# A change to a kernel

A Trainium2 kernel in raw Bass. Each change is traced through the code before it is run; then its result is given, and at the end why.

## The inputs

From the reference program:

~~~python
D_MODEL = 1024
BATCH = 1
SEQ = 1024
DEPTH = 1
N_MIXERS = 2
N_ATTN_LAYERS = (DEPTH + N_MIXERS - 1) // N_MIXERS
N_CONV_LAYERS = DEPTH // N_MIXERS
HEAD_DIM = 64
N_Q_HEADS = D_MODEL // HEAD_DIM
N_KV_HEADS = 4
GQA_GROUP = N_Q_HEADS // N_KV_HEADS
WINDOW = 128
Q_DIM = N_Q_HEADS * HEAD_DIM
KV_DIM = N_KV_HEADS * HEAD_DIM
QKV_DIM = Q_DIM + 2 * KV_DIM
NUM_BUCKETS = 32
MAX_EXACT = NUM_BUCKETS // 2
MAX_DISTANCE = 128
CONV_CHANNELS = D_MODEL
CONV_WIDTH = 31
N_EXPERTS = 32
TOP_K = 4
D_EXPERT = D_MODEL
SWIGLU_LIMIT = 7.0
SWIGLU_ALPHA = 1.702
EXPERT_BLOCK = 128
NORM_EPS = 1e-5
NEG_INF = -1e30
kernel_name = "hybrid_swa_conformer_moe_adaln"
_drawn_inputs = setup_inputs
def setup_inputs(seed: int = 0) -> dict:
    key = jax.random.key(seed)
    ks = jax.random.split(key, 32)
    D, E, F = D_MODEL, N_EXPERTS, D_EXPERT
    nrm = lambda k, shape, s: jax.random.normal(k, shape, jnp.float32) * s
    return {
        "x": nrm(ks[0], (BATCH, SEQ, D), 1.0),
        "c": nrm(ks[1], (BATCH, D), 1.0),
        "w_mod": nrm(ks[2], (DEPTH, D, 6 * D), 0.5 * D ** -0.5),
        "b_mod": nrm(ks[3], (DEPTH, 6 * D), 0.02),
        "norm_mix_g": 1.0 + nrm(ks[4], (DEPTH, D), 0.02),
        "norm_ffn_g": 1.0 + nrm(ks[5], (DEPTH, D), 0.02),
        "attn_w_qkv": nrm(ks[6], (N_ATTN_LAYERS, D, QKV_DIM), D ** -0.5),
        "attn_b_qkv": nrm(ks[7], (N_ATTN_LAYERS, QKV_DIM), 0.02),
        "attn_w_o": nrm(ks[8], (N_ATTN_LAYERS, Q_DIM, D), Q_DIM ** -0.5),
        "attn_b_o": nrm(ks[9], (N_ATTN_LAYERS, D), 0.02),
        "attn_sinks": nrm(ks[10], (N_ATTN_LAYERS, N_Q_HEADS), 0.5),
        "rel_bias_table": nrm(ks[11], (NUM_BUCKETS, N_Q_HEADS), 0.5),
        "conv_w_in": nrm(ks[12], (N_CONV_LAYERS, D, 2 * CONV_CHANNELS), D ** -0.5),
        "conv_b_in": nrm(ks[13], (N_CONV_LAYERS, 2 * CONV_CHANNELS), 0.02),
        "conv_w_dw": nrm(ks[14], (N_CONV_LAYERS, CONV_WIDTH, CONV_CHANNELS), CONV_WIDTH ** -0.5),
        "conv_b_dw": nrm(ks[15], (N_CONV_LAYERS, CONV_CHANNELS), 0.02),
        "conv_ln_g": 1.0 + nrm(ks[16], (N_CONV_LAYERS, CONV_CHANNELS), 0.02),
        "conv_ln_b": nrm(ks[17], (N_CONV_LAYERS, CONV_CHANNELS), 0.02),
        "conv_w_out": nrm(ks[18], (N_CONV_LAYERS, CONV_CHANNELS, D), CONV_CHANNELS ** -0.5),
        "conv_b_out": nrm(ks[19], (N_CONV_LAYERS, D), 0.02),
        "router_w": nrm(ks[20], (DEPTH, D, E), D ** -0.5),
        "router_b": nrm(ks[21], (DEPTH, E), 0.01),
        "moe_w_in": nrm(ks[22], (DEPTH, E, D, 2 * F), D ** -0.5),
        "moe_b_in": nrm(ks[23], (DEPTH, E, 2 * F), 0.02),
        "moe_w_out": nrm(ks[24], (DEPTH, E, F, D), F ** -0.5),
        "moe_b_out": nrm(ks[25], (DEPTH, E, D), 0.02),
        "final_norm_g": 1.0 + nrm(ks[26], (D,), 0.02),
    }
def setup_inputs(seed=0):
    import zlib
    import numpy as np
    out = dict(_drawn_inputs(seed))
    spreads = {}
    factors = {'norm_mix_g': 8.0,
     'norm_ffn_g': 3.404,
     'attn_b_qkv': 6.055,
     'attn_b_o': 5.728,
     'attn_sinks': 59.876,
     'router_b': 21.902,
     'moe_b_in': 8.0,
     'moe_b_out': 41.676,
     'final_norm_g': 7.717}
    for name, (base, spread) in spreads.items():
        noise = np.random.default_rng([zlib.crc32(name.encode()), seed]).standard_normal(out[name].shape)
        drawn = base * np.exp(spread * noise) if base else spread * noise
        out[name] = __import__('jax').numpy.asarray(drawn.astype(out[name].dtype))
    for name, factor in factors.items():
        out[name] = (out[name] * factor).astype(out[name].dtype)
    return out
~~~

## The kernel

This version passes the check below. Parts that the changes do not touch are left out, as marked.

~~~python
import numpy as np
import concourse.bass as bass
from concourse import mybir
from contextlib import ExitStack
P = 128
D = 1024
SEQ = 1024
KT = D // P
TT = SEQ // P
HD = 64
NQ, NKV, GRP = 16, 4, 4
QKV = 1536
# ... lines 13 to 19 left out
RROW = 3 * P
# ... lines 21 to 27 left out
PIECE = 4096
NPIECE = 6
# ... lines 30 to 32 left out
MCOLS = 512
NMOD = 6 * D // MCOLS
V_BMOD, V_GMIX, V_GFFN, V_BQKV, V_BO, V_N = 0, 48, 56, 64, 76, 84
# ... lines 36 to 41 left out
def program(nc, x, c, w_mod, vecs, w_qkv, w_o, sinks, rel_table, router_w, router_b,
# ... lines 43 to 50 left out
    with ctx:
        def sb(name, shape, dt=f32):
            return ctx.enter_context(nc.sbuf_tensor(name, shape, dt))
        def sem(name):
            return ctx.enter_context(nc.semaphore(name))
        bias_rows_d = nc.dram_tensor("bias_rows_d", [NQ, P, RROW], f32).ap()
# ... lines 57 to 61 left out
        ring = sb("ring", [P, NPIECE * PIECE])
        xr = sb("xr", [P, TT, D])
        U = sb("U", [P, 18432])
        def piece(p):
            return ring[:, p * PIECE:(p + 1) * PIECE]
        wq = ring[:, 0:2 * PIECE].rearrange("p (k n) -> p k n", k=KT)
        wkv = piece(2).rearrange("p (k n) -> p k n", k=KT)
        hT = ring[:, 3 * PIECE:5 * PIECE].rearrange("p (k n) -> p k n", k=KT)
        attnT = hT
        wo = wq
        late = 2 * PIECE
        scores = ring[:, late:late + 2048].rearrange("p (b h n) -> p b h n", b=2, h=GRP)
        heads = ring[:, late + 2048:late + 2560].rearrange("p (b n) -> p b n", b=2)
        gated = ring[:, late + 2560:late + 3072]
        junk2 = ring[:, late + 3072:late + 3584].bitcast(mybir.dt.bfloat16)
        mask = ring[:, late + 3584:late + 3648].rearrange("p (t e) -> p t e", t=2)
        ids_f = ring[:, late + 3648:late + 3840]
        macc = ring[:, late + 3840:late + 4096].rearrange("p (t e) -> p t e", t=TT)
        probsT = ring[:, 5 * PIECE:5 * PIECE + 2048].rearrange("p (b n) -> p b n", b=2)
        gmB = ring[:, 5 * PIECE + 2048:5 * PIECE + 3072]
        gboB = ring[:, 5 * PIECE + 3072:6 * PIECE]
# ... lines 83 to 85 left out
        stages = [U[:, 0:PIECE], U[:, PIECE:2 * PIECE], piece(5), piece(3)]
        stage_of = [0, 1, 2, 3, 0, 1, 2, 0, 1, 2, 0, 1]
        mod_sum = U[:, 15872:16896].rearrange("p (b n) -> p b n", b=2)
        qT = U[:, 0:8192].rearrange("p (h m n) -> p h m n", h=2, m=KT)
        kT = U[:, 8192:12288].rearrange("p (g n) -> p g n", g=NKV)
# ... lines 91 to 101 stand in the diff
        xT = U[:, 6144:8192].rearrange("p (k n) -> p k n", k=KT)
        actT = U[:, 0:2048].rearrange("p (k n) -> p k n", k=KT)
        yT = U[:, 2048:4096].rearrange("p (k n) -> p k n", k=KT)
        ysb = U[:, 8192:10240].rearrange("p (b n) -> p b n", b=2)
# ... lines 106 to 130 left out
        col = [U[0:E, 18208 + n:18209 + n] for n in range(16)]
        keycol, rankcol, wcol, bcol, ovcol, nbcol, ostcol, endcol, incol, thrcol, ovrcol, tabcol, slotcol = col[0:13]
# ... lines 133 to 142 left out
        yg = ring[:, 0:NYG * TOPK * D].rearrange("p (b j n) -> p b j n", b=NYG, j=TOPK)
        outb = ring[:, 16384:18432].rearrange("p (b n) -> p b n", b=2)
        junk3 = ring[:, 18432:19456]
        ident = sb("ident", [P, P])
        ones = sb("ones", [P, P])
# ... lines 148 to 152 left out
        modT = sb("modT", [P, 48])
        cT = sb("cT", [P, KT])
        cS = sb("cS", [P, KT])
        cA = sb("cA", [P, KT])
        Am = sb("Am", [P, KT])
# ... lines 158 to 160 left out
        table = sb("table", [NBUCKET, NQ])
        sinkB = sb("sinkB", [P, NQ])
        nsink = sb("nsink", [P, NQ])
        ss = sb("ss", [P, 3 * TT + 2])
# ... lines 165 to 167 left out
        rstd = sb("rstd", [P, 3 * TT + 2])
# ... lines 169 to 199 left out
        def bank(b, n=1):
            return ps[:, 512 * b:512 * (b + n)]
        s_c = sem("c_loaded"); s_vec = sem("vecs_loaded")
        s_x = [sem(f"x_loaded{t}") for t in range(TT)]
        s_small = sem("bias_inputs_loaded"); s_bv = sem("v_bias_and_sinks_loaded"); s_router = sem("router_loaded")
        s_mod = [sem(f"mod_piece_loaded{b}") for b in range(4)]
        s_msum = sem("mod_summed"); s_modmm = sem("mod_product"); s_modT = sem("modT_ready")
        s_wkv = sem("wkv_loaded"); s_wq = sem("wq_loaded"); s_const = sem("constants_ready"); s_p = sem("pool_chain")
        s_v = sem("dve_chain"); s_a = sem("act_chain")
# ... lines 209 to 215 stand in the diff
        s_qkv = sem("qkv_product"); s_qa = sem("qkv_by_act"); s_qv = sem("qkv_by_dve"); s_kd = sem("k_doubled")
        s_wo = [sem(f"wo_loaded{z}") for z in range(2)]
        s_sc = sem("scores_product"); s_sadd = sem("scores_biased"); s_nm = sem("negmax_ready")
# ... lines 219 to 221 left out
        s_rec = sem("denominators_ready"); s_gt = sem("gated_ready"); s_dg = sem("diag_ready"); s_bc = sem("broadcast_product"); s_gB = sem("gates_broadcast"); s_xb = sem("x_plus_bias")
# ... lines 223 to 243 left out
        s_og = sem("overflow_rows_gathered"); s_ox = sem("overflow_rows_transposed"); s_oxT = sem("overflow_xT_ready")
        s_omm = sem("overflow_product"); s_ogr = sem("overflow_glu_ready"); s_osg = sem("overflow_sigmoid_ready")
        s_oact = sem("overflow_act_ready"); s_ome = sem("overflow_down_evacuated"); s_oyt = sem("overflow_y_transposed")
# ... lines 247 to 257 stand in the diff
            else:
                eng.wait_ge(s_qa, by_act.index(n) + 1)
        def o_start(t):
# ... lines 261 to 286 left out
        def _(sp):
# ... lines 288 to 290 left out
            def load_mod(n):
                earlier = [m for m in range(n) if stage_of[m] == stage_of[n]]
                if earlier:
                    sp.wait_ge(s_msum, earlier[-1] + 1)
                sp.dma_start(stages[stage_of[n]].rearrange("p (t n) -> p t n", t=KT), mod_v[n])\
# ... lines 296 to 325 stand in the diff
            for h in range(NQ):
                g, r = h // GRP, h % GRP
                place = g * GRP + (r % 2) * 2 + r // 2
                src = bass.AP(tensor=bias_rows_d.tensor, offset=h * P * RROW + P - 1, ap=[[RROW - 1, P], [1, 2 * P]])
                sp.dma_start(relT[:, place, :], src).then_inc(s_T, 16)
            wo_v = w_o.rearrange("(k p) n -> p k n", p=P)
            for z in range(2):
                sp.wait_ge(s_qkv, len(groups) + (z + 1) * KT)
# ... lines 334 to 337 left out
            def store_x1(t):
                sp.wait_ge(s_x1, 2 * t + 2)
                sp.dma_start(acc_d[t * P:(t + 1) * P, :], xr[:, t, :]).then_inc(s_x1d, 16)
            sp.wait_ge(s_x1, 2)
            for b in range(2):
                sp.dma_start(acc_d[SEQ + b * P:SEQ + (b + 1) * P, :], xr[:, 0, :]).then_inc(s_x1d, 16)
# ... lines 344 to 356 left out
            for r in range(E):
                e = sp.value_load(experts[:, r:r + 1], min_val=0, max_val=E - 1)
                for p in range(NPIECE):
                    if r:
                        sp.wait_ge(s_mm, (r - 1) * 16 + steps_to[p])
                    elif p == 1:
# ... lines 363 to 365 left out
            for t in range(TT):
                sp.dma_start(xr[:, t, :], acc_d[t * P:(t + 1) * P, :]).then_inc(s_x[t], 16)
            for t in range(TT):
                sp.wait_ge(s_ob, t + 1)
                sp.dma_start(out[t * P:(t + 1) * P, :], xr[:, t, :]).then_inc(s_st[t % 2], 16)
# ... lines 371 to 375 left out
            with sp.If(n_more >= 1):
# ... lines 377 to 384 left out
                for t in range(TT):
                    sp.dma_start(xr[:, t, :], acc_d[t * P:(t + 1) * P, :]).then_inc(s_x[t], 16)
# ... lines 387 to 392 left out
        def _(pool):
            pc = [0]
            def link(ins):
                pc[0] += 1
                ins.then_inc(s_p, 1)
# ... lines 398 to 403 stand in the diff
                               base=0, pattern=[[-1, P]], channel_multiplier=1)
            pool.affine_select(out=tri[:, :], in_=ones[:, :], compare_op=ALU.is_gt, fill=0.0,
                               base=0, pattern=[[1, P]], channel_multiplier=-1)
# ... lines 407 to 409 left out
            def rstd_of(first, n):
                link(pool.tensor_scalar(var[:, first:first + n], ss[:, first:first + n], 1.0 / D, EPS, ALU.mult, ALU.add))
                return pool.tensor_tensor(out=rstd[:, first:first + n], in0=var[:, first:first + n],
                                          in1=mhalf[:, 0:n], op=ALU.pow)
# ... lines 414 to 419 stand in the diff
            for n in range(TT):
                pool.wait_ge(s_sq2, n + 1)
                rstd_of(TT + n, 1).then_inc(s_rstd2, 1)
# ... lines 423 to 469 left out
            link(pool.tensor_scalar(var[0:n, at:at + 1], ss[0:n, at:at + 1], ss[0:n, at + 1:at + 2], EPS, ALU.add, ALU.add))
            pool.tensor_tensor(out=rstd[0:n, at:at + 1], in0=var[0:n, at:at + 1], in1=mhalf[0:n, 0:1], op=ALU.pow)\
# ... lines 472 to 524 left out
        def _(act):
# ... lines 526 to 530 left out
            act.dma_start(table[:, :], rel_table).then_inc(s_small, 16)
            act.dma_start(bucketR, bucket_rows).then_inc(s_small, 16)
            act.dma_start(fillR, window_fill).then_inc(s_small, 16)
            act.wait_ge(s_c, 16)
# ... lines 535 to 559 stand in the diff
                if kind == "k":
                    for z in range(2):
                        part = slice(64 * z, 64 * z + 64)
                        last = act.activation(kT[part, 2 * m + z, h * 512:h * 512 + 512], bank(n % 4)[part, :], ACT.Identity,
                                              bias=vecT[part, V_BQKV + 8 + m:V_BQKV + 9 + m])
                else:
                    if m == 0:
# ... lines 567 to 572 stand in the diff
                act.wait_ge(s_ptr, u + 1)
                if u >= 2:
                    act.wait_ge(s_pv, u - 1)
                src = bank(4).rearrange("p (h k n) -> p h k n", h=2, k=2)
                dst = probsT[:, u % 2, 0:512].rearrange("p (h k n) -> p h k n", h=2, k=2)
                lo_k = 0 if u // NKV else 1
                act.activation(dst[:, :, lo_k:, :], src[:, :, lo_k:, :], ACT.Copy).then_inc(s_pta, 1)
            def heads_evacuate(u):
                b, g = u // NKV, u % NKV
                act.wait_ge(s_ot, u + 1)
                act.activation(attnT[:, 2 * g:2 * g + 2, b * P:(b + 1) * P],
                               bank(6)[:, 0:256].rearrange("p (m n) -> p m n", m=2), ACT.Copy).then_inc(s_at, 1)
            def exps(u):
                z = 0 if u // NKV else P
                act.wait_ge(s_nm, u + 1)
                for r in range(GRP):
                    act.activation(scores[:, u % 2, r, z:], scores[:, u % 2, r, z:], ACT.Exp,
                                   bias=negm[:, u % 2, r:r + 1], accum_out=rs[:, u % 2, r:r + 1])
                act.activation(es[:, u % 2, :], dsk[:, u % 2, :], ACT.Exp).then_inc(s_exp, 1)
            def squares2(t):
# ... lines 593 to 595 left out
                act.activation(junk2, xr[:, t, :], ACT.Square, accum_out=ss[:, TT + t:TT + t + 1]).then_inc(s_sq2, 1)
            def h2_evacuate(t, h):
# ... lines 598 to 600 left out
                for k in range(4 * h, 4 * h + 4):
                    last = act.activation(h2T[:, t % 2, k, :], bank(2)[:, (k % 4) * P:(k % 4 + 1) * P], ACT.Identity,
                                          scale=Af[:, k:k + 1], bias=modT[:, 24 + k:25 + k])
                last.then_inc(s_h2a, 1)
            exps(0)
            for u in range(STEPS):
# ... lines 607 to 612 left out
                if u - 1 in q_late:
                    m, z = q_late[u - 1]
                    act.wait_ge(s_qkv, len(groups) + u)
                    act.activation(qT[:, 1, m, z * 256:z * 256 + 256], bank(7)[:, 0:256], ACT.Identity, scale=0.125,
                                   bias=bq8[:, m:m + 1])\
# ... lines 618 to 624 left out
            def rows_evacuate(r, q):
# ... lines 626 to 628 left out
                for k in range(q * each, (q + 1) * each):
                    at = k % each * (512 // each)
                    last = act.activation(xT[:, k, 0:n], bank(4 + q % 2)[:, at:at + n], ACT.Identity,
                                          scale=Af[:, k:k + 1], bias=modT[:, 24 + k:25 + k])
                last.then_inc(s_xT, 1)
            def final_squares(t):
                act.wait_ge(s_x[t], 32)
                if t:
                    act.wait_ge(s_sq3, t)
                act.activation(junk5, xr[:, t, :], ACT.Square, accum_out=ss[:, 16 + t:17 + t]).then_inc(s_sq3, 1)
            def slot(r):
                n = WIDTHS[r]
                for j in range(8):
                    act.wait_ge(s_gr, r * 8 + j + 1)
                    act.activation(sbuf_[:, j % 2, 0:n], gbuf[:, j % 2, 0:n], ACT.Sigmoid, scale=1.702)\
# ... lines 644 to 649 left out
                for m in range(8):
# ... lines 651 to 653 left out
                    act.activation(yT[:, m, 0:n], bank(m % 4)[:, 0:n], ACT.Identity, scale=modT[:, 40 + m:41 + m],
                                   bias=biasT[:, 16 + m, r:r + 1]).then_inc(s_me, 1)
# ... lines 656 to 665 left out
            for h in range(2):
                half = slice(h * 512, h * 512 + 512)
                act.wait_ge(s_ye, y_done[E - 1] + h + 1)
                act.activation(junk5[0:n, half], ysb[0:n, 0, half], ACT.Square, scale=D ** -0.5,
                               accum_out=ss[0:n, 3 * TT + h:3 * TT + h + 1]).then_inc(s_lsq, 1)
            act.wait_ge(s_over, 1)
            n_more = act.value_load(n_over, min_val=0, max_val=NOVER)
            with act.If(n_more >= 1):
                with act.Fori(0, NOVER) as i:
                    with act.If(i < n_more):
                        act.wait_ge(s_ox, i * 1 + 1)
                        for k in range(KT):
                            last = act.activation(xT[:, k, 0:P], bank(4 + k // 4)[:, k % 4 * P:(k % 4 + 1) * P], ACT.Identity,
                                                  scale=Af[:, k:k + 1], bias=modT[:, 24 + k:25 + k])
                        last.then_inc(s_oxT, 1)
                        for j in range(8):
                            act.wait_ge(s_ogr, i * 8 + j + 1)
                            act.activation(sbuf_[:, j % 2, 0:P], gbuf[:, j % 2, 0:P], ACT.Sigmoid, scale=1.702).then_inc(s_osg, 1)
                        for m in range(8):
                            act.wait_ge(s_omm, i * 16 + 8 + m + 1)
                            act.activation(yT[:, m, 0:P], bank(m % 4)[:, 0:P], ACT.Identity, scale=modT[:, 40 + m:41 + m],
                                           bias=bias_now[:, 16 + m:17 + m]).then_inc(s_ome, 1)
                for t in range(TT):
# ... lines 689 to 691 left out
                    act.activation(junk3, xr[:, t, :], ACT.Square, accum_out=ss[:, 16 + t:17 + t]).then_inc(s_sq3, 1)
        @block.vector
        def _(dve):
# ... lines 695 to 697 left out
                ins.then_inc(s_v, 1)
                dve.wait_ge(s_v, vc[0])
            dve.wait_ge(s_cs, 1)
# ... lines 701 to 706 stand in the diff
                dve.tensor_scalar(p_e[quarter, :], p_f[quarter, :], float(j * E), None, ALU.subtract)
            link(dve.tensor_copy(e_f[:, :], e_i))
            link(dve.tensor_copy(token_f[:, :], tok_i[:, :]))
            dve.tensor_scalar(token_f[:, :], token_f[:, :], 1.0, None, ALU.add)
# ... lines 711 to 716 stand in the diff
                                  in1=vecT[:, 4 * n:4 * n + 4], op=ALU.add).then_inc(s_modT, 1)
                dve.wait_ge(s_modT, n + 1)
            def mod_sum_of(n):
                b = stage_of[n]
                dve.wait_ge(s_mod[b], 16 * (stage_of[:n].count(b) + 1))
                if n >= 2:
                    dve.wait_ge(s_modmm, n - 1)
                w = stages[b].rearrange("p (t n) -> p t n", t=KT)
                link(dve.tensor_scalar(mod_sum[:, n % 2, :], w[:, 0, :], cA[:, 0:1], None, ALU.mult))
                for t in range(1, KT):
                    ins = dve.scalar_tensor_tensor(out=mod_sum[:, n % 2, :], in0=w[:, t, :], scalar=cA[:, t:t + 1],
                                                   in1=mod_sum[:, n % 2, :], op0=ALU.mult, op1=ALU.add)
                    if t < KT - 1:
# ... lines 730 to 754 stand in the diff
            for n, (kind, t, _) in enumerate(groups):
                if kind == "v":
# ... lines 757 to 762 stand in the diff
                        mod_sum_of(piece_n + 2)
# ... lines 764 to 775 stand in the diff
            dve.wait_ge(s_T, NQ * 16)
            def scores_in(u):
                b, g = u // NKV, u % NKV
# ... lines 779 to 784 left out
                dve.tensor_tensor(out=s, in0=src, in1=relT[:, g * GRP:(g + 1) * GRP, z:], op=ALU.add).then_inc(s_sadd, 1)
# ... lines 786 to 791 left out
            def probs_out(u):
# ... lines 793 to 799 left out
                link(dve.tensor_tensor(out=den[:, u % 2, :], in0=rs[:, u % 2, :], in1=es[:, u % 2, :], op=ALU.add))
                dve.reciprocal(rec[:, u % 2, :], den[:, u % 2, :]).then_inc(s_rec, 1)
            def heads_out(u):
# ... lines 803 to 808 left out
                by = rec[:, u % 2, :].rearrange("p (a r o) -> p a r o", a=2, o=1).to_broadcast([P, 2, 2, HD])
                dve.tensor_tensor(out=dst, in0=src, in1=by, op=ALU.mult).then_inc(s_o, 1)
            def residual(t, h):
# ... lines 812 to 816 left out
                dve.tensor_tensor(out=xr[:, t, cols], in0=xr[:, t, cols], in1=gated, op=ALU.add).then_inc(s_x1, 1)
            def norm2(t):
# ... lines 819 to 822 left out
                dve.tensor_scalar(xn2[:, t % 2, :], xr[:, t, :], rstd[:, TT + t:TT + t + 1], None, ALU.mult)\
                    .then_inc(s_xn2, 1)
            def choose(t):
# ... lines 826 to 828 left out
                link(dve.tensor_tensor(out=lg[:, :], in0=bank(3)[:, 0:E], in1=brB[:, :], op=ALU.add))
# ... lines 830 to 833 left out
                link(dve.tensor_tensor(out=onehot,
                                       in0=here.rearrange("p (j o) -> p j o", o=1).to_broadcast([P, TOPK, E]),
                                       in1=e_f[:, :].rearrange("p (o e) -> p o e", o=1).to_broadcast([P, TOPK, E]),
                                       op=ALU.is_equal))
                dve.tensor_reduce(out=mask[:, t % 2, :], in_=onehot.rearrange("p j e -> p e j"), axis=AX.X,
                                  op=ALU.add).then_inc(s_mask, 1)
                dve.wait_ge(s_mask, t + 1)
                if t:
                    dve.tensor_tensor(out=macc[:, t, :], in0=macc[:, t - 1, :], in1=mask[:, t % 2, :], op=ALU.add).then_inc(s_macc, 1)
# ... lines 843 to 848 left out
            def places(t):
                here = destf[:, t * TOPK:(t + 1) * TOPK]
                dve.wait_ge(s_rank, t + 1)
                link(dve.tensor_tensor(out=ohp[:, :, :], in0=onehot,
                                       in1=bank(3)[:, 0:E].rearrange("p (o e) -> p o e", o=1).to_broadcast([P, TOPK, E]),
                                       op=ALU.mult))
                link(dve.tensor_reduce(out=here, in_=ohp[:, :, :], axis=AX.X, op=ALU.add))
# ... lines 856 to 858 left out
            def add_list(t):
                dve.wait_ge(s_list, t + 1)
                src = bank(3)[:, 288:288 + IDS]
                if t:
                    ins = dve.tensor_tensor(out=ids_f, in0=src, in1=ids_f, op=ALU.add)
# ... lines 864 to 889 left out
            link(dve.scalar_tensor_tensor(out=junk4, in0=keyrow, scalar=keycol4, in1=ones[:, 0:E], op0=ALU.is_gt, op1=ALU.mult,
                                          accum_out=rankcol4))
# ... lines 892 to 900 left out
            for b, rows in ((0, P), (1, IDS - P)):
                link(dve.tensor_scalar(spare[:, b:b + 1], p_f[:, :], float(SEQ + 1 + b * P), None, ALU.add))
                link(dve.tensor_scalar(no_row[0:rows, b, :], bank(6)[0:rows, 32 * b:32 * b + 32], 0.0, spare[0:rows, b:b + 1],
                                       ALU.is_equal, ALU.mult))
                dve.scalar_tensor_tensor(out=sum_rows[0:rows, b, :], in0=no_row[0:rows, b, :], scalar=-1.0,
                                         in1=bank(6)[0:rows, 32 * b:32 * b + 32], op0=ALU.add, op1=ALU.add)
            link(dve.scalar_tensor_tensor(out=junk, in0=perm, scalar=1.0, in1=row_w[0:E, :], op0=ALU.mult, op1=ALU.mult,
                                          accum_out=wcol))
            dve.scalar_tensor_tensor(out=junk, in0=perm, scalar=1.0, in1=row_iota[0:E, 0:E], op0=ALU.mult, op1=ALU.mult,
                                     accum_out=slotcol)
            link(dve.scalar_tensor_tensor(out=destf[:, :], in0=eidx, scalar=float(SEQ), in1=destf[:, :], op0=ALU.mult, op1=ALU.add))
            link(dve.tensor_scalar(ovcol, cnt_col, wcol, 0.0, ALU.subtract, ALU.max))
            link(dve.tensor_scalar(nbcol, ovcol, 0.0, None, ALU.is_gt))
            for over in range(P, SEQ, P):
                ins = dve.scalar_tensor_tensor(out=nbcol, in0=ovcol, scalar=float(over), in1=nbcol, op0=ALU.is_gt, op1=ALU.add)
# ... lines 916 to 928 left out
            dve.tensor_scalar(dg[:, 2, :], ident[0:E, 0:E], ovrcol, None, ALU.mult).then_inc(s_dgs, 1)
# ... lines 930 to 954 left out
            def rows_gate(r):
                dve.wait_ge(s_gg, gathers[r + 1] * 16)
                for b, rows in blocks(r):
                    last = dve.scalar_tensor_tensor(out=junk_e[0:rows, b, :], in0=e_f[0:rows, :], scalar=rows3[0:rows, 0, r:r + 1],
                                                    in1=slot_gates[0:rows, b, :], op0=ALU.is_equal, op1=ALU.mult,
                                                    accum_out=gate[0:rows, b:b + 1])
                last.then_inc(s_gate, 1)
                dve.wait_ge(s_gate, r + 1)
            def rows_out(r, rounds):
                dve.wait_ge(s_sg_in, gathers[r + 1] * 16)
                for q, (b, h) in enumerate(y_rounds(r)):
# ... lines 966 to 970 left out
                    dve.scalar_tensor_tensor(out=half, in0=bank((4 if b else 6) + h)[0:rows, :], scalar=gate[0:rows, b:b + 1],
                                             in1=half, op0=ALU.mult, op1=ALU.add).then_inc(s_ye, 1)
            def slot(r):
                n = WIDTHS[r]
                def up(j):
                    dve.wait_ge(s_mm, r * 16 + j + 1)
                    dve.tensor_scalar(gbuf[:, j % 2, 0:n], bank(j % 4)[:, 0:n], biasT[:, j, r:r + 1], 7.0,
                                      ALU.add, ALU.min).then_inc(s_gr, 1)
                    dve.tensor_scalar(lbuf[j % 3][:, 0:n], bank(j % 4)[:, 256:256 + n], biasT[:, 8 + j, r:r + 1], -6.0,
                                      ALU.add, ALU.max).then_inc(s_je, 1)
# ... lines 981 to 994 left out
            def output_places():
                dve.tensor_copy(dest, destf[:, :])
                link(dve.tensor_tensor(out=oh_all[:, :, :],
                                       in0=eidx.rearrange("p (t o) -> p t o", o=1).to_broadcast([P, TT * TOPK, E]),
                                       in1=e_f[:, :].rearrange("p (o e) -> p o e", o=1).to_broadcast([P, TT * TOPK, E]),
# ... lines 1000 to 1002 left out
                link(dve.tensor_tensor(out=oh_val[:, :, :], in0=oh_all[:, :, :],
                                       in1=flat.rearrange("p (n o) -> p n o", o=1).to_broadcast([P, TT * TOPK, E]), op=ALU.mult))
                link(dve.tensor_reduce(out=all_gates, in_=oh_val.rearrange("p (t j) e -> p t e j", j=TOPK), axis=AX.X, op=ALU.add))
                dve.engine_nop().then_inc(s_yd, 1)
                for v in range(1, 3):
                    link(dve.tensor_tensor(out=oh_val[:, :, :], in0=oh_all[:, :, :],
                                           in1=rows3[:, v, :].rearrange("p (o e) -> p o e", o=1).to_broadcast([P, TT * TOPK, E]),
                                           op=ALU.mult))
                    link(dve.tensor_reduce(out=ysum[:, v, :], in_=oh_val[:, :, :], axis=AX.X, op=ALU.add))
                link(dve.tensor_tensor(out=inside, in0=destf[:, :], in1=ysum[:, 1, :], op=ALU.is_ge))
                dve.tensor_tensor(out=flat_o, in0=flat, in1=inside, op=ALU.mult)
                link(dve.tensor_tensor(out=ydf, in0=destf[:, :], in1=ysum[:, 2, :], op=ALU.add))
# ... lines 1015 to 1021 left out
            for t in range(TT):
                dve.wait_ge(s_rstd3, t + 1)
                dve.scalar_tensor_tensor(out=xr[:, t, :], in0=xr[:, t, :], scalar=rstd[:, 16 + t:17 + t],
# ... lines 1025 to 1030 left out
            dve.scalar_tensor_tensor(out=xg[0:n, 0, :], in0=ysb[0:n, 0, :], scalar=rstd[0:n, 3 * TT:3 * TT + 1], in1=fgB[0:n, :],
                                     op0=ALU.mult, op1=ALU.mult).then_inc(s_lob, 1)
            s_done = s_dg
# ... lines 1034 to 1038 left out
            def finish(t):
# ... lines 1040 to 1042 left out
                dve.scalar_tensor_tensor(out=outb[:, t % 2, :], in0=xr[:, t, :], scalar=rstd[:, 16 + t:17 + t],
# ... lines 1044 to 1046 left out
            with dve.If(n_more >= 1):
                with dve.Fori(0, NOVER) as i:
                    with dve.If(i < n_more):
# ... lines 1050 to 1052 left out
                        for j in range(8):
                            dve.wait_ge(s_omm, i * 16 + j + 1)
                            dve.tensor_scalar(gbuf[:, j % 2, 0:P], bank(j % 4)[:, 0:P], bias_now[:, j:j + 1], 7.0,
                                              ALU.add, ALU.min).then_inc(s_ogr, 1)
                            dve.tensor_scalar(lbuf[j % 3][:, 0:P], bank(j % 4)[:, 256:256 + P], bias_now[:, 8 + j:9 + j], -6.0,
                                              ALU.add, ALU.max)
# ... lines 1059 to 1067 left out
                for t in range(TT + 1):
                    if t < TT:
                        dve.wait_ge(s_x[t], 48)
                        dve.wait_ge(s_yg[t % NYG], 64 * (t // NYG + 1))
                        for j in range(TOPK):
                            ins = dve.scalar_tensor_tensor(out=xr[:, t, :], in0=yg[:, t % NYG, j, :],
                                                           scalar=gates_o[:, t, j:j + 1], in1=xr[:, t, :],
                                                           op0=ALU.mult, op1=ALU.add)
# ... lines 1076 to 1082 left out
        def _(pe):
            pe.wait_ge(s_const, 1)
            pe.wait_ge(s_vec, 16)
            pe.transpose(bank(6)[:, 0:V_N], vecr[:, :], ident[0:V_N, 0:V_N]).then_inc(s_vT, 1)
            def mod_products(n):
                if n == 0:
                    pe.wait_ge(s_vecT, 1)
                elif n >= 2:
                    pe.wait_ge(s_modT, n - 1)
                pe.wait_ge(s_msum, n + 1)
                for q in range(4):
# ... lines 1094 to 1121 stand in the diff
                                         start=(k == 0), stop=(k == KT - 1))
                    else:
                        w = wq if kind == "q" else wkv
# ... lines 1125 to 1137 stand in the diff
                    pe.wait_ge(s_sadd, u)
                for place in range(GRP):
                    r = head_at(place)
                    part = slice(64 * (r % 2), 64 * (r % 2) + 64)
# ... lines 1142 to 1146 left out
            def probs_transpose(u):
# ... lines 1148 to 1151 left out
                for place in range(GRP):
                    for kb in range(0 if u // NKV else 1, 2):
                        last = pe.transpose(bank(4, 2)[:, (place * 2 + kb) * P:(place * 2 + kb + 1) * P],
                                            scores[:, u % 2, place, kb * P:(kb + 1) * P], ident[:, :])
# ... lines 1156 to 1170 left out
            def heads_transpose(u):
                pe.wait_ge(s_o, u + 1)
                for z in range(2):
                    last = pe.transpose(bank(6)[:, z * P:(z + 1) * P], heads[:, u % 2, z * P:(z + 1) * P], ident[:, :])
                last.then_inc(s_ot, 1)
            pe.wait_ge(s_qa, len(by_act))
            pe.wait_ge(s_qv, len(by_dve))
# ... lines 1178 to 1193 left out
            def q_product(m, z):
                pe.wait_ge(s_qa, len(by_act) + 2 * m + z)
                for k in range(KT):
                    last = pe.matmul(bank(7)[:, 0:256], wq[:, k, m * P:(m + 1) * P], hT[:, k, 512 + z * 256:768 + z * 256],
                                     start=(k == 0), stop=(k == KT - 1))
                last.then_inc(s_qkv, 1)
            def xn2_transpose(t, h):
# ... lines 1201 to 1203 left out
                for k in range(4):
                    last = pe.transpose(bank(2)[:, k * P:(k + 1) * P],
                                        xn2[:, t % 2, (4 * h + k) * P:(4 * h + k + 1) * P], ident[:, :])
# ... lines 1207 to 1218 left out
            def ranks(t):
                pe.wait_ge(s_mask, t + 1)
                last = pe.matmul(bank(3)[:, 0:E], tri[:, :], mask[:, t % 2, :], start=True, stop=(t == 0))
                if t:
                    last = pe.matmul(bank(3)[:, 0:E], ones[:, :], macc[:, t - 1, :], start=False, stop=True)
# ... lines 1224 to 1252 left out
            pe.matmul(bank(2)[:, 256:256 + E], ones[:, :], macc[:, TT - 1, :], start=True, stop=True)
            for j in range(TOPK):
                last = pe.matmul(bank(2)[j * E:(j + 1) * E, 288:289], macc[:, TT - 1, :], ones[:, 0:1], start=True, stop=True)
# ... lines 1256 to 1264 left out
            pe.matmul(bank(3)[0:1, 161:162], nbcol, ones[0:E, 0:1], start=True, stop=True).then_inc(s_ost, 1)
            pe.wait_ge(s_dgs, 1)
            pe.matmul(bank(3)[:, 192:288], ones[0:E, :], dg.rearrange("p v e -> p (v e)"), start=True, stop=True).then_inc(s_rows, 1)
            pe.wait_ge(s_tab, 1)
            pe.matmul(bank(2)[0:1, 0:64], slotcol, member, start=True, stop=True)
            pe.matmul(bank(2)[0:1, 64:128], ones[0:E, 0:1], places_o, start=True, stop=True).then_inc(s_tabp, 1)
# ... lines 1271 to 1439 left out
~~~

## The check

Each version is built for the chip and then run in the instruction-level simulator with its race detector on. The run must end, and the outputs must be finite and agree with the reference within bounds. A version can fail by a data race, a semaphore race, a deadlock, NaN or inf, wrong values, a read of memory that it has not written, or a refusal by the build. The simulator fills memory that was never written with NaN and refuses most reads of bytes that still belong to an earlier tile.

## Change 1, to the kernel above

~~~diff
--- before.py
+++ after.py
@@ -91,11 +91,12 @@
         vv = U[:, 12288:14336].rearrange("p (t n) -> p t n", t=TT)
         relT = U[:, 14336:18432].rearrange("p (h n) -> p h n", h=NQ)
         junk1 = U[:, 8192:9216]
-        xn1 = ring[:, 0:2 * PIECE].rearrange("p (b n) -> p b n", b=TT)
+        cpad = U[:, 16896:17152].rearrange("p (t n) -> p t n", t=KT)
+        scale_x = U[:, 17408:18432].rearrange("p (t n) -> p t n", t=TT)
         rowsR = U[0:NQ, 14336:14720]
         bucketR = U[0:NBUCKET, 14720:15104]
         fillR = U[0:NQ, 15104:15488]
-        diag = ring[:, late + 2560:late + 2816].rearrange("p (b n) -> p b n", b=2)
+        diag = ring[:, late:late + 2048].rearrange("p (b n) -> p b n", b=2 * KT)
         xn2 = U[:, 0:2048].rearrange("p (b n) -> p b n", b=2)
         h2T = U[:, 2048:4096].rearrange("p (b k n) -> p b k n", b=2, k=KT)
         xg = U[:, 4096:6144].rearrange("p (b n) -> p b n", b=2)
@@ -209,7 +210,7 @@
         s_pl = sem("place_row_ready"); s_cs = sem("sigmoid_c"); s_ca = sem("silu_c")
         s_vT = sem("vecs_transposed"); s_vecT = sem("vecT_ready")
         s_sq = sem("squares_done"); s_rstd = sem("rstd_ready")
-        s_xn = sem("xn_ready"); s_xt = sem("x_transposed"); s_hta = sem("hT_by_act"); s_htv = sem("hT_by_dve")
+        s_xn = sem("x_scales_ready"); s_mpp = sem("mod_partial_product"); s_xt = sem("x_transposed"); s_hta = sem("hT_by_act"); s_htv = sem("hT_by_dve")
         s_coef = sem("norm_coefs")
         s_R = sem("bias_row_product"); s_Rs = sem("bias_rows_ready"); s_Rd = sem("bias_rows_stored")
         s_T = sem("bias_tables_loaded")
@@ -247,11 +248,16 @@
         s_go = sem("overflow_dma_goes"); s_oye = sem("overflow_y_evacuated"); s_oyst = sem("overflow_y_stored"); s_ov = sem("overflow_dve_chain")
         s_yd = sem("y_places_ready"); s_yg = [sem(f"y_gathered{b}") for b in range(NYG)]
         s_acc = sem("rows_added"); s_sq3 = sem("squares3_done"); s_rstd3 = sem("rstd3_ready"); s_ob = sem("out_ready"); s_st = [sem(f"out_stored{b}") for b in range(2)]
-        groups = [("k", m, h) for m in range(2) for h in range(2)] + [("v", t, 0) for t in range(TT)] \
-            + [("q", m, 0) for m in range(KT)]
+        groups = [(kind, m, h) for h in range(2)
+                  for kind, m in [("k", 0), ("k", 1)] + [("v", 4 * h + t) for t in range(4)]] + [("q", m, 0) for m in range(KT)]
+        tile_after = {0: 4, 1: 5, 2: 6, 3: 7}
+        NPART = 4
+        def x_bank(t, h):
+            return (2 * t + h) % 4 if t < 4 else 4 + h
         by_act = [n for n, g in enumerate(groups) if g[0] != "v"]
         by_dve = [n for n, g in enumerate(groups) if g[0] == "v"]
-        mod_after = {1: (4,), 2: (5,), 3: (6,), 5: (7,), 7: (8,), 10: (9,), 12: (10,), 13: (11,)}
+        mod_after = {5: (4,), 6: (5,), 7: (6,), 9: (7,), 11: (8,), 12: (9,), 13: (10,), 14: (11,)}
+        gates_after = {15: range(KT), 16: range(KT, 2 * KT)}
         def wait_group_evacuated(eng, n):
             if groups[n][0] == "v":
                 eng.wait_ge(s_qv, by_dve.index(n) + 1)
@@ -296,30 +302,25 @@
                     .then_inc(s_mod[stage_of[n]], 16)
             def load_x(t):
                 sp.dma_start(xr[:, t, :], x[t * P:(t + 1) * P, :]).then_inc(s_x[t], 16)
-            load_mod(0)
-            load_x(0)
-            load_mod(1)
-            load_x(1)
-            load_mod(2)
-            load_mod(3)
-            for t in range(2, TT):
+            for n in range(4):
+                load_mod(n)
+            for t in range(4):
                 load_x(t)
             wq_v = w_qkv.rearrange("(k p) n -> p k n", p=P)
             sp.dma_start(wkv, wq_v[:, :, D:QKV]).then_inc(s_wkv, 16)
-            for n in range(4, 9):
-                load_mod(n)
-            sp.wait_ge(s_xt, 2 * TT)
+            for t in range(4, TT):
+                load_x(t)
             for z in range(2):
                 sp.dma_start(wq[:, :, z * 512:z * 512 + 512], wq_v[:, :, z * 512:z * 512 + 512]).then_inc(s_wq, 16)
-            for n in range(9, NMOD):
+            for n in range(4, NMOD):
                 load_mod(n)
-            sp.wait_ge(s_Rs, 1)
-            sp.dma_start(bias_rows_d, rowsR.rearrange("h (o n) -> h o n", o=1).to_broadcast([NQ, P, RROW])).then_inc(s_Rd, 16)
             sp.wait_ge(s_qa, 4)
             for g in range(NKV):
                 here = slice(64 * (g % 2), 64 * (g % 2) + 64)
                 there = slice(64 - 64 * (g % 2), 128 - 64 * (g % 2))
                 sp.dma_start(kT[there, g, :], kT[here, g, :]).then_inc(s_kd, 16)
+            sp.wait_ge(s_Rs, 1)
+            sp.dma_start(bias_rows_d, rowsR.rearrange("h (o n) -> h o n", o=1).to_broadcast([NQ, P, RROW])).then_inc(s_Rd, 16)
             sp.wait_ge(s_Rd, 16)
             sp.wait_ge(s_modmm, NMOD)
             sp.wait_ge(s_pl, 1)
@@ -398,6 +399,7 @@
                 pool.wait_ge(s_p, pc[0])
             pool.memset(mhalf[:, :], -0.5)
             pool.memset(ones[:, :], 1.0)
+            pool.memset(cpad, 0.0)
             link(pool.memset(ident[:, :], 0.0))
             pool.iota(places_i, pattern=[[1, IDS]], base=0, channel_multiplier=0)
             pool.affine_select(out=ident[:, :], in_=ident[:, :], compare_op=ALU.not_equal, fill=1.0,
@@ -414,6 +416,8 @@
             for t in range(TT):
                 pool.wait_ge(s_sq, t + 1)
                 rstd_of(t, 1).then_inc(s_rstd, 1)
+                pool.wait_ge(s_rstd, t + 1)
+                pool.tensor_scalar(scale_x[:, t, :], ident[:, :], rstd[:, t:t + 1], None, ALU.mult).then_inc(s_xn, 1)
             pool.wait_ge(s_gB, 1)
             for t in range(TT):
                 pool.tensor_tensor(out=xr[:, t, :], in0=xr[:, t, :], in1=gboB, op=ALU.add).then_inc(s_xb, 1)
@@ -535,25 +539,31 @@
             act.activation(cS[:, :], cT[:, :], ACT.Sigmoid).then_inc(s_cs, 1)
             act.wait_ge(s_vT, 1)
             act.activation(vecT[:, :], bank(6)[:, 0:V_N], ACT.Copy).then_inc(s_vecT, 1)
-            for t in range(TT + 1):
-                if t < TT:
-                    act.wait_ge(s_x[t], 16)
-                    if t:
-                        act.wait_ge(s_sq, t)
-                    act.activation(junk1, xr[:, t, :], ACT.Square, accum_out=ss[:, t:t + 1]).then_inc(s_sq, 1)
-                if t >= 1:
-                    act.wait_ge(s_rstd, t)
-                    act.activation(xn1[:, t - 1, :], xr[:, t - 1, :], ACT.Copy, scale=rstd[:, t - 1:t]).then_inc(s_xn, 1)
+            def squares(t):
+                act.wait_ge(s_x[t], 16)
+                if t:
+                    act.wait_ge(s_sq, t)
+                act.activation(junk1, xr[:, t, :], ACT.Square, accum_out=ss[:, t:t + 1]).then_inc(s_sq, 1)
+            def tile_evacuate(t):
+                act.wait_ge(s_xt, 2 * t + 1)
+                for k in range(4):
+                    last = act.activation(hT[:, k, t * P:(t + 1) * P], bank(x_bank(t, 0))[:, k * P:(k + 1) * P],
+                                          ACT.Identity, scale=Am[:, k:k + 1], bias=modT[:, k:k + 1])
+                last.then_inc(s_hta, 1)
+            squares(0)
+            squares(1)
+            squares(2)
+            act.wait_ge(s_coef, 1)
+            tile_evacuate(0)
+            squares(3)
+            for t in range(1, 4):
+                tile_evacuate(t)
             act.dma_start(bvB[:, :], vecs.rearrange("r n -> (r n)")[(V_BQKV + 10) * P:(V_BQKV + 12) * P]
                            .partition_broadcast(P)).then_inc(s_bv, 16)
             act.dma_start(sinkB[:, :], sinks.partition_broadcast(P)).then_inc(s_bv, 16)
-            act.wait_ge(s_coef, 1)
-            for t in range(TT):
-                act.wait_ge(s_xt, 2 * t + 1)
-                for k in range(4):
-                    last = act.activation(hT[:, k, t * P:(t + 1) * P], bank(2 * t % 4)[:, k * P:(k + 1) * P],
-                                          ACT.Identity, scale=Am[:, k:k + 1], bias=modT[:, k:k + 1])
-                last.then_inc(s_hta, 1)
+            for t in range(4, TT):
+                squares(t)
+            act.wait_ge(s_sq, TT)
             for n in by_act:
                 kind, m, h = groups[n]
                 act.wait_ge(s_qkv, n + 1)
@@ -567,6 +577,11 @@
                         act.wait_ge(s_msum, NMOD)
                     last = act.activation(qT[:, 0, m, :], bank(n % 4), ACT.Identity, scale=0.125, bias=bq8[:, m:m + 1])
                 last.then_inc(s_qa, 1)
+                if n == 0:
+                    tile_evacuate(4)
+                elif n == 1:
+                    for t in range(5, TT):
+                        tile_evacuate(t)
             act.dma_start(brB[:, :], router_b.partition_broadcast(P)).then_inc(s_router, 16)
             act.dma_start(wr[:, :, :], router_w.rearrange("(k p) n -> p k n", p=P)).then_inc(s_router, 16)
             def probs_evacuate(u):
@@ -701,6 +716,7 @@
             dve.tensor_tensor(out=cA[:, :], in0=cT[:, :], in1=cS[:, :], op=ALU.mult).then_inc(s_ca, 1)
             dve.wait_ge(s_ca, 1)
             dve.wait_ge(s_const, 1)
+            dve.tensor_copy(cpad[:, :, 0:1], cA[:, :].rearrange("p (t o) -> p t o", o=1)).then_inc(s_ca, 1)
             link(dve.tensor_copy(p_f[:, :], p_i[:, :]))
             for j in range(TOPK):
                 quarter = slice(j * E, (j + 1) * E)
@@ -711,6 +727,9 @@
             dve.tensor_copy(place_row[:, :], places_i).then_inc(s_pl, 1)
             dve.wait_ge(s_vecT, 1)
             dve.tensor_scalar(bq8[:, :], vecT[:, V_BQKV:V_BQKV + 8], 0.125, None, ALU.mult)
+            dve.wait_ge(s_small, 48)
+            dve.wait_ge(s_R, 1)
+            dve.tensor_tensor(out=rowsR, in0=bank(5)[0:NQ, 0:RROW], in1=fillR, op=ALU.add).then_inc(s_Rs, 1)
             def mod_evacuate(n):
                 dve.wait_ge(s_modmm, n + 1)
                 dve.tensor_tensor(out=modT[:, 4 * n:4 * n + 4], in0=bank(6 + n % 2)[:, 4 * n:4 * n + 4],
@@ -730,25 +749,23 @@
                         link(ins)
                     else:
                         ins.then_inc(s_msum, 1)
-            for n in range(4):
-                mod_sum_of(n)
-                if n:
-                    mod_evacuate(n - 1)
-            mod_evacuate(3)
+            for n in range(NPART):
+                dve.wait_ge(s_mpp, n + 1)
+                if n >= 2:
+                    dve.wait_ge(s_modmm, n - 1)
+                dve.tensor_copy(mod_sum[:, n % 2, :], bank(4)).then_inc(s_msum, 1)
+                mod_evacuate(n)
             link(dve.scalar_tensor_tensor(out=Am[:, :], in0=modT[:, 8:16], scalar=1.0,
                                           in1=vecT[:, V_GMIX:V_GMIX + 8], op0=ALU.add, op1=ALU.mult))
             dve.engine_nop().then_inc(s_coef, 1)
-            for t in range(TT):
+            def tile_out(t):
                 dve.wait_ge(s_xt, 2 * t + 2)
                 for k in range(4, 8):
-                    last = dve.tensor_scalar(hT[:, k, t * P:(t + 1) * P], bank((2 * t + 1) % 4)[:, (k - 4) * P:(k - 3) * P],
+                    last = dve.tensor_scalar(hT[:, k, t * P:(t + 1) * P], bank(x_bank(t, 1))[:, (k - 4) * P:(k - 3) * P],
                                              Am[:, k:k + 1], modT[:, k:k + 1], ALU.mult, ALU.add)
                 last.then_inc(s_htv, 1)
-            dve.wait_ge(s_small, 48)
-            dve.wait_ge(s_R, 1)
-            dve.tensor_tensor(out=rowsR, in0=bank(5)[0:NQ, 0:RROW], in1=fillR, op=ALU.add).then_inc(s_Rs, 1)
-            mod_sum_of(4)
-            mod_sum_of(5)
+            for t in range(4):
+                tile_out(t)
             dve.wait_ge(s_bv, 32)
             dve.tensor_scalar(nsink[:, :].rearrange("p (g a r) -> p g a r", g=NKV, a=2),
                               sinkB[:, :].rearrange("p (g r a) -> p g a r", g=NKV, a=2), -1.0, None, ALU.mult)
@@ -757,6 +774,11 @@
                     dve.wait_ge(s_qkv, n + 1)
                     dve.tensor_tensor(out=vv[:, t, :], in0=bank(n % 4)[:, 0:256], in1=bvB[:, :], op=ALU.add)\
                         .then_inc(s_qv, 1)
+                if n in tile_after:
+                    tile_out(tile_after[n])
+                if n == 3:
+                    mod_sum_of(4)
+                    mod_sum_of(5)
                 for piece_n in mod_after.get(n, ()):
                     mod_evacuate(piece_n)
                     if piece_n + 2 < NMOD:
@@ -764,12 +786,11 @@
             dve.scalar_tensor_tensor(out=Af[:, :], in0=modT[:, 32:40], scalar=1.0,
                                      in1=vecT[:, V_GFFN:V_GFFN + 8], op0=ALU.add, op1=ALU.mult)
             link(dve.tensor_tensor(out=gbo[:, :], in0=modT[:, 16:24], in1=vecT[:, V_BO:V_BO + 8], op=ALU.mult))
+            dve.wait_ge(s_qkv, by_dve[-1] + 1)
             for n in range(2 * KT):
                 k = n % KT
                 col = modT[:, 16 + k:17 + k] if n < KT else gbo[:, k:k + 1]
-                if n >= 2:
-                    dve.wait_ge(s_bc, n - 1)
-                dve.tensor_scalar(diag[:, n % 2, :], ident[:, :], col, None, ALU.mult).then_inc(s_dg, 1)
+                dve.tensor_scalar(diag[:, n, :], ident[:, :], col, None, ALU.mult).then_inc(s_dg, 1)
             dve.wait_ge(s_bc, 2 * KT)
             dve.tensor_copy(gmB, bank(4, 2))
             dve.tensor_copy(gboB, bank(6, 2)).then_inc(s_gB, 1)
@@ -1094,28 +1115,53 @@
                     last = pe.matmul(bank(6 + n % 2)[:, 4 * n + q:4 * n + q + 1],
                                      mod_sum[:, n % 2, q * P:(q + 1) * P], ones[:, 0:1], start=True, stop=True)
                 last.then_inc(s_modmm, 1)
-            for n in range(4):
-                mod_products(n)
+            def mod_partials(n):
+                pe.wait_ge(s_mod[stage_of[n]], 16)
+                if n:
+                    pe.wait_ge(s_msum, n)
+                else:
+                    pe.wait_ge(s_ca, 2)
+                w = stages[stage_of[n]].rearrange("p (t n) -> p t n", t=KT)
+                for a in range(2):
+                    for g in range(4):
+                        t = 2 * g + a
+                        last = pe.matmul(bank(4)[32 * g:32 * g + 32, :], cpad[:, t, :], w[:, t, :], start=(a == 0), stop=(a == 1))
+                last.then_inc(s_mpp, 1)
+            def x_transpose(t):
+                pe.wait_ge(s_xn, t + 1)
+                if t == 4:
+                    pe.wait_ge(s_msum, NPART)
+                    pe.wait_ge(s_Rs, 1)
+                elif t > 4:
+                    pe.wait_ge(s_hta, t)
+                    pe.wait_ge(s_htv, t)
+                elif t >= 2:
+                    pe.wait_ge(s_hta, t - 1)
+                    pe.wait_ge(s_htv, t - 1)
+                for h in range(2):
+                    for k in range(4):
+                        last = pe.matmul(bank(x_bank(t, h))[:, k * P:(k + 1) * P],
+                                         xr[:, t, (4 * h + k) * P:(4 * h + k + 1) * P], scale_x[:, t, :], start=True, stop=True)
+                    last.then_inc(s_xt, 1)
             pe.wait_ge(s_small, 48)
             pe.matmul(bank(5)[0:NQ, 0:RROW], table[:, :], bucketR, start=True, stop=True).then_inc(s_R, 1)
-            for t in range(TT):
-                pe.wait_ge(s_xn, t + 1)
-                for h in range(2):
-                    n = 2 * t + h
-                    if n >= 4:
-                        pe.wait_ge(s_htv if h else s_hta, (n - 4) // 2 + 1)
-                    for k in range(4):
-                        last = pe.transpose(bank(n % 4)[:, k * P:(k + 1) * P],
-                                            xn1[:, t, (4 * h + k) * P:(4 * h + k + 1) * P], ident[:, :])
-                    last.then_inc(s_xt, 1)
+            for n in range(NPART):
+                mod_partials(n)
+                mod_products(n)
+            for t in range(4):
+                x_transpose(t)
             pe.wait_ge(s_wkv, 16)
-            pe.wait_ge(s_hta, TT)
-            pe.wait_ge(s_htv, TT)
             for n, (kind, m, h) in enumerate(groups):
                 if n >= 4:
                     wait_group_evacuated(pe, n - 4)
                 if n == by_dve[-1] + 1:
                     pe.wait_ge(s_wq, 32)
+                if kind == "v":
+                    pe.wait_ge(s_hta, m + 1)
+                    pe.wait_ge(s_htv, m + 1)
+                else:
+                    pe.wait_ge(s_hta, 4 * h + 4)
+                    pe.wait_ge(s_htv, 4 * h + 4)
                 for k in range(KT):
                     if kind == "v":
                         last = pe.matmul(bank(n % 4)[:, 0:256], hT[:, k, m * P:(m + 1) * P], wkv[:, k, 256:512],
@@ -1125,13 +1171,15 @@
                         last = pe.matmul(bank(n % 4), w[:, k, m * P:(m + 1) * P], hT[:, k, h * 512:h * 512 + 512],
                                          start=(k == 0), stop=(k == KT - 1))
                 last.then_inc(s_qkv, 1)
+                if n in tile_after:
+                    x_transpose(tile_after[n])
                 for piece_n in mod_after.get(n, ()):
                     mod_products(piece_n)
-            pe.wait_ge(s_modT, NMOD)
-            for n in range(2 * KT):
-                pe.wait_ge(s_dg, n + 1)
-                pe.matmul(bank(4, 4)[:, n * P:(n + 1) * P], ones[:, :], diag[:, n % 2, :], start=True, stop=True)\
-                    .then_inc(s_bc, 1)
+                for b in gates_after.get(n, ()):
+                    pe.wait_ge(s_modT, NMOD)
+                    pe.wait_ge(s_dg, b + 1)
+                    pe.matmul(bank(4, 4)[:, b * P:(b + 1) * P], ones[:, :], diag[:, b, :], start=True, stop=True)\
+                        .then_inc(s_bc, 1)
             def scores_product(u):
                 b, g = u // NKV, u % NKV
                 if u >= 1:
~~~

### Trace

1. Diff, in order.
- Buffers: `xn1` is removed. `cpad` is U[16896:17152], `scale_x` is U[17408:18432], and `diag` becomes 16 blocks at ring[8192:10240].
- Semaphores: `s_mpp` is added and `s_xn` is renamed in purpose.
- `groups` is reordered by half. New: `tile_after`, `NPART`, `x_bank`, `gates_after`; `mod_after` gets new keys.
- SP: load order changes, the `s_xt` wait before wq goes, and the bias-row store moves after the kT doubling.
- Pool: cpad memset and scale_x products.
- ACT: squares and evacuations are interleaved and the xn1 copy is gone.
- DVE: cpad column copy, rowsR earlier, mod_sum copied from bank 4 for pieces 0-3, tiles 4-7 inside the group loop, diag without the per-block wait.
- PE: partial products in bank 4, scaled transposes, gate broadcasts inside the group loop.

2. Arithmetic of the partials. `cpad[:, t, :]` is [128,32], zero except column 0, which is cA[:, t]. The output goes to bank(4)[32g:32g+32, :], 512 fp32, exactly one bank. For g=3, t=6 then 7, at partitions 96-127. Row 32g holds two t terms and the other 31 rows hold zeros. `start=(a == 0)` clears one quadrant × bank, so the four groups, open together, do not disturb each other; the Trainium skill's PSUM page gives that zero region. All 128 rows are written before `dve.tensor_copy(mod_sum..., bank(4))`. `mod_products` sums partitions with ones, giving the full c·w. Output starts at 0/32/64/96 are legal column tiles, and the printed `bank(2)[j * E:(j + 1) * E, 288:289]` matmul has the same form.

3. cpad initialisation. Pool memsets it before the constants are signalled, and DVE has `dve.wait_ge(s_const, 1)` immediately before its column copy. cA is covered by `s_ca` 1. The copy takes `s_ca` to 2, and PE waits for 2 before piece 0. The exact instruction raising `s_const` is left out.

4. Partial handshakes. n=0: PE waits s_mod[0]≥16, s_mpp=1; DVE copies, s_msum=1; products wait 1, s_modmm=1; DVE evacuates, s_modT=1. n=1: PE waits s_msum≥1, so bank 4 has been read. n=2: DVE waits s_modmm≥1 before reusing mod_sum buffer 0, and products(2) waits s_modT≥1 for bank 6. n=3 likewise with 2. Does load_mod(4) overwrite stage 0 while PE reads it? It waits s_msum≥1, raised after s_mpp≥1. Loads 5 and 6 wait 2 and 3. Closed.

5. hT over stage 3 (piece 3). ACT writes after `s_coef`, which follows modT piece 3 and so s_mpp=4. DVE's own tile_out follows the same wait. No later piece uses stage 3.

6. Scaled transpose. out[f, tok] = Σp xr[p,f]·diag(rstd)[p,tok], the normalised transpose. Pool waits `s_rstd` t+1 before scale_x. It reads ident after linked Pool instructions whose completion came later than the ident select. The chain x load → s_sq → s_rstd → s_xn orders PE's read of xr. The later Pool add into xr waits for s_gB, which is behind all s_bc and hence all transposes.

7. Banks of the transposes. t=0: 0,1; t=1: 2,3; t=2: 0,1 after hta/htv≥1; t=3: 2,3 after ≥2. Group 0 waits hta/htv≥4, so banks 0-3 are free. t=4: banks 4,5. Bank 4 is covered by s_msum≥4, bank 5 by s_Rs≥1. t=5,6,7 wait hta/htv≥5,6,7. ACT reads the even bank and DVE the odd one (or 4 and 5), so those two never meet.

8. Can ACT and PE block each other? ACT does squares 0,1,2, then evacuation 0 (s_xt≥1), then square 3. PE needs s_xn≥4 only at tile 3, while tile 2 needs evacuation 0. Then evacuations 1-3 and squares 4-7 follow. At n=0 ACT waits s_qkv≥1, evacuates k, then tile 4; at n=1, tiles 5,6,7. DVE takes tiles 4,5,6,7 at n=0,1,2,3. PE's transpose 6, after group 2, needs tile 5 from both, available. Group 6 (k, h=1) needs 8, with transpose 7 issued after group 3. It moves on.

9. Group counts. by_act is 0,1,6,7,12..19; by_dve is 2-5, 8-11. Group 4 waits s_qa≥1, 6 waits s_qv≥1, 10 waits s_qa≥3, 16 waits s_qa≥5. SP's `s_qa` 4 still means all four k groups. junk1 overlaps kT, but `act.wait_ge(s_sq, TT)` stands before the first k write. SP issues x 4-7 without an earlier blocking wait, so that wait can be met.

10. Later mod pieces. DVE sums 4 and 5 at n=3, with s_modmm≥3 and 4 already reached. PE products(4) follow group 5; DVE n=5 evacuates 4 and sums 6; n=6: 5/7; n=7: 6/8; n=9: 7/9; n=11: 8/10; n=12: 9/11; n=13: 10; n=14: 11. Each load n waits on the earlier user of its stage: 7 on msum 5, 8 on 6, 9 on 7, 10 on 8, 11 on 9. Every one is met before DVE needs the piece. ACT at q0 waits msum 12; group 16 alone depends on that evacuation, so products(9) through (11) are not behind it. No cycle.

11. diag over wkv (piece 2). DVE waits `s_qkv, by_dve[-1] + 1` = 12, so every k and v product has finished. PE reads block b after s_dg≥b+1, following groups 15 and 16. Outputs: b 0-7 in banks 4,5 (free since hta/htv 8), b 8-15 in banks 6,7 (free at s_modT 12). Dropping the alternating wait is harmless with 16 separate blocks. scores shares these bytes, but DVE waits s_bc≥16 before going on to scores_in.

12. Removed `sp.wait_ge(s_xt, 2 * TT)` protected xn1 in pieces 0 and 1. With xn1 gone, no printed early access touches those bytes, so the early wq load stands.

13. relT over rowsR, mod_sum, cpad and scale_x. SP waits s_Rd≥16, s_modmm≥12 and s_pl. products(11) come after every cpad and scale_x read in PE program order, and matmuls complete in order. Could `places_i` or another constant scratch share cpad or scale_x? Its line is left out; nothing printed places it there. The bias store waits s_Rs, raised early by DVE after s_small and s_R, neither of which needs SP's later work.

14. bvB: ACT issues it after evacuations 0-3. DVE waits s_bv only after tile_out(3), so neither holds the other.

15. Weighing. Banks, semaphore counts, stage reuse and arithmetic all close on printed lines. The riskiest new access is diag written over wkv, closed by `dve.wait_ge(s_qkv, by_dve[-1] + 1)`; next is bank 4/5 reuse at t=4, closed by the s_msum and s_Rs waits. The residual risk is an unprinted overlap in U above 16896. The forecast is that the version passes.

Verdict before the run: it passes the check (chance of passing: 87 in 100).

### Result

The version passed the check.

## Why change 1 passed

A near version failed with a data race:

~~~text
RaceCondition: Single-core race (core 0)
WRITE(U) without proper synchronization with prior op WRITE(U) which is Activation instruction #31, but this WRITE is only synchronized with Activation instructions through #30.
Prior Instruction I-2848 : ACT Activation wait:S[squares_done]>=7 out=[dt.float32@U_set+8192:[[18432, 128], [1, 1024]], dt.float32@ss_set+7:[[26, 128], [1, 1]]] in=[dt.float32@xr_set+7168:[[8192, 128], [1, 1024]], 0, 1, 0] func=ActivationFunctionType.Square  update:S[squares_done]++1
[cut]
~~~

From that version to this one:

~~~diff
--- before.py
+++ after.py
@@ -564,4 +564,5 @@
             for t in range(4, TT):
                 squares(t)
+            act.wait_ge(s_sq, TT)
             for n in by_act:
                 kind, m, h = groups[n]
~~~

`junk1 = U[:, 8192:9216]` lies on `kT = U[:, 8192:12288]`. Every `squares(t)` writes junk1, and the first k evacuation writes U from 8192. The near version's message names the last square: `wait:S[squares_done]>=7`, output `U_set+8192`, accumulator at `ss_set+7`. That is `squares(7)`. The later write is cut off; likely it is the first k activation of group 0.

In the earlier kernel ACT waited `act.wait_ge(s_rstd, t)` up to t=8 for the xn1 copy, and rstd 8 follows s_sq 8, so the last square had completed. The change removes that copy. Group 0 now needs only tiles 0-3 (`pe.wait_ge(s_hta, 4 * h + 4)` with h=0), so `act.wait_ge(s_qkv, n + 1)` says nothing about square 7. The near version differs only by lacking `act.wait_ge(s_sq, TT)`, which waits for all eight squares.

The message does not print the later writer, but the repair is a wait on ACT itself; read together, they indicate that the checker wants a wait or an explicit drain even between two overlapping ScalarE writes. The Trainium skill's PSUM page calls the ScalarE queue strict FIFO, but states nothing that settles two overlapping ScalarE writes, so harm on a chip is unclear and not run.

The trace in hindsight. The forecast was right. Step 9 decided it: it set junk1 against kT and quoted `act.wait_ge(s_sq, TT)`, though step 15 ranked diag over wkv as riskier. One statement is false. Step 10: "group 16 alone depends on that evacuation"; groups 17, 18 and 19 wait for groups 13, 14 and 15, which ACT evacuates after q0, so group 16 is only the first. products(11) still follow group 14, ahead of all of them. Steps 3 and 13 left open the line raising `s_const` and the place of `places_i`; the pass found no fault there. Step 6 rested on the partly unprinted ident chain.

To carry over. When a change removes a stage whose wait also proved an engine's earlier scratch write complete, check what that engine next writes over the scratch bytes, and whether a printed wait still covers the last scratch write.
